# A change to a kernel

A Trainium2 kernel in Tile. Each change is traced through the code before it is run; then its result is given, and at the end why.

## The inputs

From the reference program:

~~~python
D_MODEL = 2048
BATCH = 1
SEQ = 256
DEPTH = 1
GRID_W = 64
HEAD_DIM = 128
N_HEADS = D_MODEL // HEAD_DIM
N_HEADS_NA = N_HEADS // 4
N_HEADS_DIL = N_HEADS - N_HEADS_NA
W_NA = N_HEADS_NA * HEAD_DIM
W_DIL = N_HEADS_DIL * HEAD_DIM
NA_ROWS = 8
NA_COLS = 16
NA_QCOLS = 16
NA_KCOLS = NA_QCOLS + NA_COLS
DIL_PAIRS = ((128, 1), (512, 4), (2048, 16))
D_FF = 5632
PLE_DIM = 256
ROPE_THETA = 10000.0
EPS = 1e-6
NEG = -1e30
kernel_name = "hymba_style_na_dilated_macaron_encoder"
_drawn_inputs = setup_inputs
def setup_inputs(seed: int = 0) -> dict:
    key = jax.random.key(seed)
    ks = jax.random.split(key, 24)
    D = D_MODEL
    f32 = jnp.float32
    def nrm(k, shape, scale):
        return jax.random.normal(k, shape, f32) * scale
    def gain(k):
        return 1.0 + 0.05 * jax.random.normal(k, (DEPTH, D), f32)
    return {
        "x": nrm(ks[0], (BATCH, SEQ, D), 1.0),
        "p": nrm(ks[1], (DEPTH, BATCH, SEQ, PLE_DIM), 1.0),
        "ffn1_pre_g": gain(ks[2]),
        "ffn1_w_gate": nrm(ks[3], (DEPTH, D, D_FF), D ** -0.5),
        "ffn1_w_up": nrm(ks[4], (DEPTH, D, D_FF), D ** -0.5),
        "ffn1_w_down": nrm(ks[5], (DEPTH, D_FF, D), D_FF ** -0.5),
        "ffn1_post_g": gain(ks[6]),
        "mix_pre_g": gain(ks[7]),
        "w_qkv": nrm(ks[8], (DEPTH, D, 3 * D), D ** -0.5),
        "na_rpb": nrm(ks[9], (DEPTH, N_HEADS_NA, 2 * NA_ROWS - 1, 2 * NA_COLS - 1), 0.1),
        "out_g": gain(ks[10]),
        "w_o": nrm(ks[11], (DEPTH, D, D), D ** -0.5),
        "mix_post_g": gain(ks[12]),
        "ffn2_pre_g": gain(ks[13]),
        "ffn2_w_gate": nrm(ks[14], (DEPTH, D, D_FF), D ** -0.5),
        "ffn2_w_up": nrm(ks[15], (DEPTH, D, D_FF), D ** -0.5),
        "ffn2_w_down": nrm(ks[16], (DEPTH, D_FF, D), D_FF ** -0.5),
        "ffn2_post_g": gain(ks[17]),
        "ple_pre_g": gain(ks[18]),
        "w_ple_gate": nrm(ks[19], (DEPTH, D, D), D ** -0.5),
        "w_ple_proj": nrm(ks[20], (DEPTH, PLE_DIM, D), PLE_DIM ** -0.5),
        "ple_post_g": gain(ks[21]),
    }
def setup_inputs(seed=0):
    import zlib
    import numpy as np
    out = dict(_drawn_inputs(seed))
    spreads = {}
    factors = {'ffn2_pre_g': 2.84, 'ffn2_post_g': 4.12, 'ple_pre_g': 18.896, 'ple_post_g': 3.03}
    for name, (base, spread) in spreads.items():
        noise = np.random.default_rng([zlib.crc32(name.encode()), seed]).standard_normal(out[name].shape)
        drawn = base * np.exp(spread * noise) if base else spread * noise
        out[name] = __import__('jax').numpy.asarray(drawn.astype(out[name].dtype))
    for name, factor in factors.items():
        out[name] = (out[name] * factor).astype(out[name].dtype)
    return out
~~~

## The kernel

This version passes the check below.

~~~python
from contextlib import ExitStack
import concourse.bass as bass
import concourse.tile as tile
from concourse import mybir
from concourse.masks import make_identity
from concourse._compat import with_exitstack
F32 = mybir.dt.float32
F32R = mybir.dt.float32r
AF = mybir.ActivationFunctionType
ALU = mybir.AluOpType
AX = mybir.AxisListType
PSUM = bass.MemoryType.PSUM
P = 128
D = 2048
S = 256
NT = S // P
DFF = 5632
PLE = 256
HD = 128
GW = 64
NB = 512
KB = NB // P
EPS = 1e-6
SUPER = 8
MID = 3
ROWS = (0, 1, 2, 3, 8, 9, 10, 11), (4, 5, 6, 7, 12, 13, 14, 15)
RQ = len(ROWS[0])
BIG = 3.0e38
@with_exitstack
def encoder_layer(ctx: ExitStack, tc: tile.TileContext, a: dict, out: bass.AP):
    nc = tc.nc
    const = ctx.enter_context(tc.tile_pool(name="const", bufs=1))
    resid = ctx.enter_context(tc.tile_pool(name="resid", bufs=1))
    acts = ctx.enter_context(tc.tile_pool(name="acts", bufs=1))
    wpool = ctx.enter_context(tc.tile_pool(name="wpool", bufs=3))
    work = ctx.enter_context(tc.tile_pool(name="work", bufs=2))
    small = ctx.enter_context(tc.tile_pool(name="small", bufs=4))
    ps_acc = ctx.enter_context(tc.tile_pool(name="ps_acc", bufs=4, space=PSUM))
    ps_tr = ctx.enter_context(tc.tile_pool(name="ps_tr", bufs=2, space=PSUM))
    ps_o = ctx.enter_context(tc.tile_pool(name="ps_o", bufs=2, space=PSUM))
    small.tile([P, 16], F32, name="align", bufs=1)
    ident = const.tile([P, P], F32, name="ident")
    make_identity(nc, ident)
    mhalf = const.tile([P, 16], F32, name="mhalf")
    nc.gpsimd.memset(mhalf, -0.5)
    unread = const.tile([P, NB], mybir.dt.bfloat16, name="unread")
    nc.scalar.activation(mhalf[:, 15:], mhalf[:, :1], AF.Copy, scale=mhalf[:, :1])
    def new_raw(name="raw"):
        return wpool.tile([P, 2, NB], F32, name=name, tag="raw", bufs=4)
    def load_rows(w, r0, n, c0):
        raw = new_raw()
        rows_ = w[r0 : r0 + n * P, c0 : c0 + NB]
        raw_loads.append(nc.sync.dma_start(raw[:, :n], rows_.rearrange("(k p) n -> p k n", p=P)))
        return raw
    def split(raw):
        n, m = raw.shape[1:]
        wh = wpool.tile([P, 2, NB], F32R, name="wh", bufs=6)[:, :, :m]
        wl = wpool.tile([P, 2, NB], F32R, name="wl", bufs=6)[:, :, :m]
        splits[:] = [
            nc.scalar.copy(wh[:, :n], raw),
            nc.vector.tensor_tensor(wl[:, :n], raw, wh[:, :n].bitcast(F32), op=ALU.subtract),
        ]
        return [(wh[:, i], wl[:, i]) for i in range(n)]
    def load_parts(w, r0, nk, c0):
        parts = []
        for k0 in range(0, nk, 2):
            n = min(2, nk - k0)
            parts += split(load_rows(w, r0 + k0 * P, n, c0)[:, :n])
        return parts
    def mac(acc, xs, parts, first=False, last=False, low_last=False):
        if low_last:
            for i, ((xh, xl), (wh, wl)) in enumerate(zip(xs, parts)):
                nc.tensor.matmul(acc, xh, wh, start=first and i == 0, stop=False)
                nc.tensor.matmul(acc, xh, wl, start=False, stop=False)
            for i, ((xh, xl), (wh, wl)) in enumerate(zip(xs, parts)):
                nc.tensor.matmul(acc, xl, wh, start=False, stop=last and i == len(parts) - 1)
            return
        for i, ((xh, xl), (wh, wl)) in enumerate(zip(xs, parts)):
            lead, tail = first and i == 0, last and i == len(parts) - 1
            nc.tensor.matmul(acc, xh, wh, start=lead, stop=False, skip_group_check=True)
            nc.tensor.matmul(acc, xl, wh, start=False, stop=False, skip_group_check=True)
            nc.tensor.matmul(acc, xh, wl, start=False, stop=tail, skip_group_check=True)
    def of_tile(lhs, t):
        tok = slice(t * P, (t + 1) * P)
        return [(hi[:, tok], lo[:, tok]) for hi, lo in lhs]
    later, raw_loads, splits, ffn_pool, sums_pool = [], [], [], [None], [None]
    block_order = []
    def block_tile(i, shape, name, dtype=F32):
        return ffn_pool[0].tile(shape, dtype, name=name, tag=f"raw_b{block_order[i]}", bufs=1)
    def product(
        acc, lhs, w, r0, c0, first=True, last=True, steps=None, ahead=None, mid=None, jobs=True, low_last=False
    ):
        nk = len(lhs)
        s0 = 0
        for n in steps or [nk % SUPER] * (nk % SUPER > 0) + [SUPER] * (nk // SUPER):
            if ahead is not None:
                ahead(s0)
            parts = load_parts(w, r0 + s0 * P, n, c0)
            for t in range(NT):
                xs = of_tile(lhs[s0 : s0 + n], t)
                lead, tail = first and s0 == 0, last and s0 + n == nk
                cut = n - MID if mid is not None and t == NT - 1 and s0 + n == nk else 0
                if cut > 0:
                    mac(acc[t], xs[:cut], parts[:cut], first=lead)
                    lead = False
                if mid is not None and t == NT - 1 and s0 + n == nk:
                    mid()
                cut = max(cut, 0)
                mac(acc[t], xs[cut:], parts[cut:], first=lead, last=tail, low_last=low_last)
            s0 += n
            if jobs:
                run_later()
    def halves(lhs, a_, b_):
        n = len(lhs) // 2
        for r0 in range(0, n, KB):
            both = [(acc, load_parts(w, r0 * P, KB, c0)) for acc, w, c0 in (a_, b_)]
            for t in range(NT):
                xs = of_tile(lhs[r0 : r0 + KB], t)
                for acc, parts in both:
                    mac(acc[t], xs, parts, first=r0 == 0, low_last=True)
        run_later()
        for acc, w, c0 in (a_, b_):
            product(acc, lhs[n:], w, n * P, c0, first=False, steps=[KB, KB], low_last=True)
    def run_later():
        for job in later:
            job()
        later.clear()
    def pair_product(lhs, sums, wa, ca, wb, cb, fill, apart):
        def bank(name):
            return ps_acc.tile([P, NB], F32, name=f"pair_{name}", tag="acc")
        rq = RQ - 2 * apart
        rows1, rows2 = ([lhs[k] for k in ks[:rq]] for ks in ROWS)
        a11, a12, a22 = of_tile(rows1, 0), of_tile(rows2, 0), of_tile(rows2, 1)
        s1, s2, s3, s4 = (x[:rq] for x in sums)
        def spans(step):
            for k0, k1 in ((0, KB), (KB, rq)):
                for k in range(k0, k1, step):
                    yield k, min(k + step, k1)
        def weight_rows(w, j, c, k0, k1):
            r0 = ROWS[j][k0] * P
            return w[r0 : r0 + (k1 - k0) * P, c : c + NB].rearrange("(k p) n -> p k n", p=P)
        def blocks(w, j, c, i):
            raw = block_tile(i, [P, RQ, NB], "raw_b")
            for k0, k1 in spans(KB):
                raw_loads.append(nc.sync.dma_start(raw[:, k0:k1], weight_rows(w, j, c, k0, k1)))
            return raw
        def add_rows(raw, w, j, c):
            for k0, k1 in spans(2):
                nc.gpsimd.dma_start(raw[:, k0:k1], weight_rows(w, j, c, k0, k1), accum_op=ALU.add)
        def split_rows(raw):
            return sum((split(raw[:, k : min(k + 2, rq)]) for k in range(0, rq, 2)), [])
        def add(x, y):
            n = 2 if apart else 4
            for k in range(0, rq, n):
                j = slice(k, min(k + n, rq))
                nc.vector.tensor_tensor(x[:, j], x[:, j], y[:, j], op=ALU.add)
        def combine(out_, x, y, op):
            nc.vector.tensor_tensor(out_, x, y, op=op)
        def copied(name, x):
            t = ffn_pool[0].tile([P, NB], F32, name=name, tag="part", bufs=3)
            nc.scalar.copy(t, x)
            return t
        def rest(w, c, accs_, i, first=False):
            ks = [x[i] for x in ROWS]
            raw = new_raw()
            rows_ = w[:, c : c + NB].rearrange("(k p) n -> p k n", p=P)
            raw_loads.append(nc.sync.dma_start(raw, rows_[:, ks[0] : ks[1] + 1 : ks[1] - ks[0]]))
            parts = split(raw)
            for t, acc in accs_:
                mac(acc, of_tile([lhs[k] for k in ks], t), parts, first=first)
        if apart:
            g0, g1, u0, u1 = (bank(x) for x in ("g0", "g1", "u0", "u1"))
            rest(wb, cb, [(1, u1), (0, u0)], RQ - 1, first=True)
            run_later()
            ra1, rb2 = blocks(wa, 0, ca, 0), blocks(wb, 1, cb, 1)
            mac(g1, a11, split_rows(ra1), first=True)
            p1 = copied("p1", g1)
            add_rows(ra1, wb, 0, cb)
            mac(u0, s4, split_rows(rb2))
            rest(wb, cb, [(1, u1), (0, u0)], RQ - 2)
            fill()
            mac(g0, s1, split_rows(ra1), first=True)
            p5 = copied("p5", g0)
            add(ra1, rb2)
            add_rows(rb2, wb, 0, cb)
            fill()
            ra2 = blocks(wa, 1, ca, 2)
        else:
            ra1 = blocks(wa, 0, ca, 0)
            g0, g1 = bank("g0"), bank("g1")
            mac(g0, a11, split_rows(ra1), first=True)
            nc.scalar.copy(g1, g0)
            add_rows(ra1, wb, 0, cb)
            run_later()
            ra2 = blocks(wa, 1, ca, 1)
            fill()
            mac(g0, a12, split_rows(ra2))
            rb2 = blocks(wb, 1, cb, 2)
            u0, u1 = bank("u0"), bank("u1")
            mac(u0, s1, split_rows(ra1), first=True)
            nc.scalar.copy(u1, u0)
            add(ra1, rb2)
            fill()
            mac(u0, s4, split_rows(rb2))
            add_rows(rb2, wb, 0, cb)
            fill()
        mac(g1, s2, split_rows(ra1))
        t4 = ra1 if apart else ra2
        add(t4, ra2 if apart else ra1)
        u0_ = copied("u0_s", g1)
        if apart:
            combine(u0_, u0_, p5, ALU.subtract)
        combine(u0_, u0, u0_, ALU.subtract)
        fill()
        mac(g1, s3, split_rows(rb2))
        if apart:
            u1_ = p5
            combine(u1_, u1_, g1, ALU.subtract)
            combine(u1_, u1, u1_, ALU.add)
            mac(g0, a12, split_rows(ra2), first=True)
        else:
            u1_ = copied("u1_s", g1)
            combine(u1_, u1, u1_, ALU.subtract)
        mac(g1, a22, split_rows(t4))
        if apart:
            rest(wa, ca, [(0, g0), (1, g1)], RQ - 2)
            rest(wa, ca, [(0, g0), (1, g1)], RQ - 1)
            combine(p1, g0, p1, ALU.add)
            g0 = p1
            fill()
        block_order[:] = [block_order[i] for i in ((1, 2, 0) if apart else (0, 2, 1))]
        return (g0, g1), (u0_, u1_)
    def accs(name):
        return [ps_acc.tile([P, NB], F32, name=f"{name}{t}", tag="acc") for t in range(NT)]
    def gain(pool, g, c0, name, tag, bufs):
        t = pool.tile([P, NB], F32, name=name, tag=tag, bufs=bufs)
        nc.sync.dma_start(t, bass.AP(tensor=g.tensor, offset=g.offset + c0, ap=[[0, P], [1, NB]]))
        return t
    def rsqrt_mean(v, n, scale):
        m = small.tile([P, 1], F32, name="m")
        r = small.tile([P, 1], F32, name="r", bufs=12)
        c = scale * scale
        nc.vector.tensor_reduce(m, v, axis=AX.X, op=ALU.add)
        nc.vector.tensor_scalar(m, m, c / n, c * EPS, op0=ALU.mult, op1=ALU.add)
        nc.gpsimd.tensor_tensor(r, m, mhalf[:, :1], op=ALU.pow)
        return r
    def squares(x, acc_col):
        nc.scalar.activation(unread, x, AF.Square, accum_out=acc_col)
    def transposed_split(x, hi, lo, t, g=None, pool=work, tag="sq", bufs=2):
        tr = ps_tr.tile([P, KB, P], F32, name="tr", tag="tr")
        for k in range(KB):
            nc.tensor.transpose(tr[:, k], x[:, k * P : (k + 1) * P], ident)
        tok = slice(t * P, (t + 1) * P)
        if g is not None:
            y = pool.tile([P, KB, P], F32, name="y_g", tag=tag, bufs=bufs)
            nc.vector.tensor_tensor(y, tr, g.unsqueeze(2).broadcast_to([P, KB, P]), op=ALU.mult)
            tr = y
        nc.scalar.copy(hi[:, :, tok], tr)
        nc.vector.tensor_tensor(lo[:, :, tok], tr, hi[:, :, tok].bitcast(F32), op=ALU.subtract)
        return tr
    def token_sums(*parts):
        n_all = sum(p_[0].shape[1] for p_ in parts)
        hi = resid.tile([P, 2, 2, n_all, P], F32R, name="sums_h", tag="h")
        lo = sums_pool[0].tile([P, 2, 2, n_all, P], F32R, name="sums_l", tag="sums_l", bufs=1)
        k0 = 0
        for a11, a12, a21, a22 in parts:
            n = a11.shape[1]
            y = [work.tile([P, 2, 2, P], F32, name="y_s", tag="sq")[:, :, :n] for _ in range(2)]
            nc.vector.tensor_tensor(y[0][:, 0], a21, a22, op=ALU.subtract)
            nc.vector.tensor_tensor(y[0][:, 1], y[0][:, 0], a11, op=ALU.subtract)
            nc.vector.tensor_tensor(y[1][:, 0], a11, a21, op=ALU.subtract)
            nc.vector.tensor_tensor(y[1][:, 1], a12, y[0][:, 1], op=ALU.add)
            for i in range(2):
                hi_, lo_ = (x[:, i, :, k0 : k0 + n] for x in (hi, lo))
                nc.scalar.copy(hi_, y[i])
                nc.vector.tensor_tensor(lo_, y[i], hi_.bitcast(F32), op=ALU.subtract)
            k0 += n
        return [
            [(hi[:, i, j, k], lo[:, i, j, k]) for k in range(n_all)]
            for i in range(2)
            for j in range(2)
        ]
    def new_split(pool, name, bufs):
        hi = pool.tile([P, KB, S], F32R, name=f"{name}_h", tag=f"{name}_h", bufs=bufs)
        lo = pool.tile([P, KB, S], F32R, name=f"{name}_l", tag=f"{name}_l", bufs=bufs)
        return hi, lo
    def rows(blocks):
        return [(hi[:, k], lo[:, k]) for hi, lo in blocks for k in range(KB)]
    dram = ctx.enter_context(tc.tile_pool(name="dram", bufs=1, space=bass.MemoryType.DRAM))
    h_kept = dram.tile([P, NT, D], F32, name="h_kept")
    stream = [None]
    def load_stream(src):
        h = stream[0] = resid.tile([P, NT, D], F32, name="h", tag="h")
        for t in range(NT):
            nc.sync.dma_start(h[:, t], src(t))
    row_g = const.tile([P, 5, D // P], F32, name="row_g")
    nc.sync.dma_start(row_g, a["row_gT"].rearrange("p (i k) -> p i k", i=5))
    xT = a["xT"].rearrange("(k p) s -> p k s", p=P)
    x_blocks = [new_split(acts, "u", D // NB) for _ in range(D // NB)]
    x_first, x_kept = [], []
    def load_x(k):
        if k % 2:
            return
        hi, lo = (u[:, k % KB : k % KB + 2] for u in x_blocks[k // KB])
        if k == 0:
            x_kept.append(block_tile(2, [P, RQ, 2, S], "xb"))
        xb = x_kept[0][:, k // 2]
        nc.sync.dma_start(xb, xT[:, k : k + 2])
        for i in range(2):
            g = row_g[:, 0, k + i : k + i + 1]
            nc.scalar.activation(hi[:, i], xb[:, i], AF.Copy, scale=g)
            nc.vector.scalar_tensor_tensor(
                lo[:, i], xb[:, i], g, hi[:, i].bitcast(F32), op0=ALU.mult, op1=ALU.subtract
            )
        x_first.append(xb)
    def load_h(k):
        t = k // KB - 1
        if not 0 <= t < NT:
            return
        xr = [new_raw() for _ in range(2)]
        with tc.issue_after(raw_loads[-1].ins):
            for i in range(2):
                rows_ = a["x"][t * P : (t + 1) * P, i * 2 * NB : (i + 1) * 2 * NB]
                nc.sync.dma_start(xr[i], rows_.rearrange("p (b n) -> p b n", n=NB))
        x_factors.append(prenorm_factor([xr[b // 2][:, b % 2] for b in range(D // NB)]))
    x_factors = []
    def prenorm_factor(x):
        ss = small.tile([P, D // NB], F32, name="ssh")
        for b in range(D // NB):
            squares(x[b], ss[:, b : b + 1])
        return rsqrt_mean(ss, D, 1.0)
    last_f = {}
    def residual(fg, ssf, scale, blocks, rs, g, sums=None, y_pool=None):
        blocks += [new_split(acts, "u", D // NB) for _ in range(D // NB)]
        r, y0 = [], []
        h = stream[0]
        for b0 in range(0, D // NB, 2):
            for t in range(NT):
                if b0 == 0:
                    r.append(rsqrt_mean(ssf[t], D, scale))
                for b in range(b0, b0 + 2):
                    cols = slice(b * NB, (b + 1) * NB)
                    fg_t = last_f.pop(t) if b == D // NB - 1 and t in last_f else fg[:, t, cols]
                    nc.vector.scalar_tensor_tensor(
                        h[:, t, cols], fg_t, r[t], h[:, t, cols], op0=ALU.mult, op1=ALU.add
                    )
                    y = transposed_split(
                        h[:, t, cols], *blocks[b], t, g[:, b * KB : (b + 1) * KB],
                        **(dict(pool=y_pool, tag="y0", bufs=8) if y_pool is not None else {}),
                    )
                    y0.append(y)
                if sums is not None and b0:
                    nc.gpsimd.dma_start(h_kept[:, t], h[:, t])
                yield
        later.append(
            lambda: rs.extend(
                prenorm_factor([h[:, t, b * NB : (b + 1) * NB] for b in range(D // NB)]) for t in range(NT)
            )
        )
        if sums is not None:
            later.append(
                lambda: sums.extend(
                    token_sums(
                        *([y[:, i : i + 2] for y in y0[j : j + 4]] for j in (0, 4) for i in (0, 2)),
                    )
                )
            )
    def square_sums():
        return [small.tile([P, D // NB], F32, name="ssf") for _ in range(NT)]
    def swiglu(pool, f, ssf, res, blocks, rs, sums, w_gate, w_up, w_down, g_post, src):
        lhs = rows(blocks)
        ffn_pool[0] = pool
        block_order[:] = 1, 2, 0
        def gated(x, t):
            y = work.tile([P, NB], F32, name="gs", tag="sq")
            nc.scalar.activation(y, x, AF.Silu, scale=rs[t])
            return y
        def open_down(b, pool_=ps_o, tag="o"):
            acc = open_[b] = [pool_.tile([P, NB], F32, name=f"down{t}", tag=tag) for t in range(NT)]
            if b in begun:
                for t in range(NT):
                    nc.scalar.copy(acc[t], f[:, t, b * NB : (b + 1) * NB])
        def scaled_out(b, t, acc, gp):
            f_t = f[:, t, b * NB : (b + 1) * NB]
            squares(acc, ssf[t][:, b : b + 1])
            if b == D // NB - 1:
                f_t = last_f[t] = pool.tile([P, NB], F32, name="fg", tag="part", bufs=3)
            nc.vector.tensor_tensor(f_t, acc, gp, op=ALU.mult)
        def down(nb, b, hid, first=True, last=True, **bank):
            if first:
                open_down(b, **bank)
            acc = open_[b]
            first = first and b not in begun
            parts = load_parts(w_down, nb * NB, KB, b * NB)
            for t in range(NT):
                mac(acc[t], of_tile(rows([hid]), t), parts, first=first, last=last)
                if last:
                    nc.scalar.copy(f[:, t, b * NB : (b + 1) * NB], acc[t])
            if last:
                begun.add(b)
        nbs, waiting, open_, left, begun = DFF // NB, [], {}, {}, set()
        def downs(nb, b, hid):
            steps = [] if b not in left else [lambda x=left.pop(b): down(x[0], b, x[1], last=False)]
            return steps + [lambda first=not steps: down(nb, b, hid, first=first)]
        def fill():
            if waiting and (job := waiting.pop(0)) is not None:
                job()
        for nb in range(nbs):
            c0 = nb * NB
            if True:
                if nb > 0:
                    gate, up = pair_product(lhs, sums, w_gate, c0, w_up, c0, fill, nb == 1)
                    if nb == nbs - 1:
                        load_stream(src)
                    gs = [gated(gate[t], t) for t in range(NT)]
                else:
                    gate, up = accs("gate"), accs("up")
                    if rs is None:
                        steps = [1, 1, 2, 4, 4, 4]
                        def ahead_gate(k):
                            for j in range(k, k + (4 if k >= KB else 1)):
                                load_x(j)
                        def ahead_up(k):
                            load_h(k)
                            if k == KB:
                                with tc.issue_after(splits[0].ins), tc.issue_after(splits[1].ins):
                                    for i, x in enumerate(x_first):
                                        g = row_g[:, 0, 2 * i : 2 * i + 2].unsqueeze(2).broadcast_to([P, 2, S])
                                        nc.vector.tensor_tensor(x, x, g, op=ALU.mult)
                                    half = [slice(t * P, (t + 1) * P) for t in range(NT)]
                                    xk = x_kept[0].rearrange("p i j s -> p (i j) s")
                                    sums[:] = token_sums(
                                        *(
                                            [xk[:, r0 : r0 + n, h_] for h_ in half for r0 in (i, j)]
                                            for i, j, n in ((0, 4, 2), (2, 6, 2), (8, 12, 2), (10, 14, 2))
                                        )
                                    )
                        product(gate, lhs, w_gate, 0, c0, steps=steps, ahead=ahead_gate)
                        product(up, lhs, w_up, 0, c0, steps=[4] * 4, ahead=ahead_up)
                        rs = x_factors
                        gs = [gated(gate[t], t) for t in range(NT)]
                    else:
                        halves(lhs, (gate, w_gate, c0), (up, w_up, c0))
                        gs = [gated(gate[t], t) for t in range(NT)]
                if nb < nbs - 1:
                    hid = new_split(pool, "hid", 2)
                else:
                    both = block_tile(0, [P, 2, KB, S], "hid_2", F32R)
                    hid = both[:, 0], both[:, 1]
                for t in range(NT):
                    y = up[t] if nb > 0 else pool.tile([P, NB], F32, name="hm", tag="part", bufs=3)
                    nc.vector.scalar_tensor_tensor(y, up[t], rs[t], gs[t], op0=ALU.mult, op1=ALU.mult)
                    later.append(lambda y=y, s_=hid, t=t: transposed_split(y, *s_, t))
            if nb < nbs - 1:
                now = (0, 1, 2) if nb == 0 else (3, 2) if nb % 2 else (0, 1)
                waiting = sum((downs(nb, b, hid) for b in now), [])
                if nb == 1: waiting.insert(1, None)
                left.update({b: (nb, hid) for b in range(D // NB) if b not in now})
        for b in (0, 1):
            down(left[b][0], b, left[b][1], last=False, **(dict(pool_=ps_acc, tag="acc") if b else {}))
            if b == 0:
                run_later()
        hrows = rows([hid])
        gains = block_tile(1, [P, D // NB, NB], "gains")
        nc.sync.dma_start(gains, bass.AP(tensor=g_post.tensor, offset=g_post.offset, ap=[[0, P], [NB, D // NB], [1, NB]]))
        for cols in ((0,), (1, 2, 3)):
            blocks_ = []
            for b in cols:
                gp = gains[:, b]
                if b > 1:
                    open_down(b, **(dict(pool_=ps_acc, tag="acc") if b == 2 else {}))
                blocks_.append((b, gp, open_[b], load_parts(w_down, nb * NB, KB, b * NB)))
            for t in range(NT):
                for b, gp, acc, parts in blocks_:
                    mac(acc[t], of_tile(hrows, t), parts, last=True)
                    scaled_out(b, t, acc[t], gp)
    def embedding_rows():
        p_raw = new_raw("p_raw")
        nc.sync.dma_start(p_raw[:, :, :S], a["pT"].rearrange("(k p) s -> p k s", p=P))
        return split(p_raw[:, :, :S])
    p_kept = dram.tile([P, NT * 2, NB], F32, name="p_kept")
    with tc.tile_pool(name="ffn1", bufs=2) as pool:
        f = pool.tile([P, NT, D], F32, name="f", bufs=1)
        sums_pool[0] = pool
        ssf, u_blocks, u_rs = square_sums(), [], []
        res = residual(f, ssf, 2.0, u_blocks, u_rs, row_g[:, 1])
        swiglu(
            pool, f, ssf, res, x_blocks, None, [],
            a["ffn1_w_gate"], a["ffn1_w_up"], a["ffn1_w_down"], a["ffn1_post_g"],
            lambda t: a["x"][t * P : (t + 1) * P],
        )
        p_rows, p_out = embedding_rows(), block_tile(2, [P, 2 * NT, NB], "pp_s")
        for b in range(2):
            acc = [ps_acc.tile([P, NB], F32, name=f"pp{t}", tag="acc") for t in range(NT)]
            product(acc, p_rows, a["w_ple_proj"], 0, b * NB, jobs=False)
            for t in range(NT):
                nc.scalar.copy(p_out[:, b * NT + t], acc[t])
                nc.gpsimd.dma_start(p_kept[:, b * NT + t], p_out[:, b * NT + t])
        list(res)
    rs = u_rs
    mix = ctx.enter_context(ExitStack())
    pool = mix.enter_context(tc.tile_pool(name="mix", bufs=1))
    with ExitStack() as att:
        mconst = att.enter_context(tc.tile_pool(name="mconst", bufs=1))
        attn = att.enter_context(tc.tile_pool(name="attn", bufs=1))
        dil_bias = mconst.tile([P, NT, S], F32, name="dil_bias")
        nc.sync.dma_start(dil_bias, a["dil_bias"].rearrange("(t p) k -> p t k", p=P))
        rope = mconst.tile([P, NT, 2, HD], F32, name="rope")
        nc.sync.dma_start(rope, a["rope"].rearrange("(t p) c d -> p t c d", p=P))
        lhs = rows(u_blocks)
        rq = []
        def query_factor():
            for t in range(NT):
                r = small.tile([P, 1], F32, name="rq", bufs=2)
                nc.vector.tensor_scalar(r, rs[t], HD**-0.5, 0.0, op0=ALU.mult, op1=ALU.add)
                rq.append(r)
        later.append(query_factor)
        def heads_transposed(acc, fac, rotate, name):
            hi, lo = (attn.tile([P, KB, S], F32R, name=f"{name}_{x}") for x in "hl")
            def turn(y, t):
                tr = ps_tr.tile([P, KB, P], F32, name="tr", tag="tr")
                for k in range(KB):
                    nc.tensor.transpose(tr[:, k], y[:, k].rearrange("p a d -> p (a d)"), ident)
                tok = slice(t * P, (t + 1) * P)
                nc.scalar.copy(hi[:, :, tok], tr)
                nc.vector.tensor_tensor(lo[:, :, tok], tr, hi[:, :, tok].bitcast(F32), op=ALU.subtract)
            for t in range(NT):
                y = attn.tile([P, KB, 2, HD // 2], F32, name="y", tag="y", bufs=2)
                src = acc[t].rearrange("p (h a d) -> p h a d", a=2, d=HD // 2)
                if rotate:
                    z = work.tile([P, KB, 2, HD // 2], F32, name="z", tag="sq")
                    cos = rope[:, t, 0].unsqueeze(1).broadcast_to([P, KB, HD])
                    nsin = rope[:, t, 1, : HD // 2].unsqueeze(1).broadcast_to([P, KB, HD // 2])
                    sin = rope[:, t, 1, HD // 2 :].unsqueeze(1).broadcast_to([P, KB, HD // 2])
                    nc.vector.scalar_tensor_tensor(
                        y.rearrange("p h a d -> p h (a d)"), acc[t].rearrange("p (h d) -> p h d", d=HD),
                        fac[t], cos, op0=ALU.mult, op1=ALU.mult,
                    )
                    nc.vector.scalar_tensor_tensor(
                        z[:, :, 0], src[:, :, 1], fac[t], nsin, op0=ALU.mult, op1=ALU.mult
                    )
                    nc.vector.scalar_tensor_tensor(
                        z[:, :, 1], src[:, :, 0], fac[t], sin, op0=ALU.mult, op1=ALU.mult
                    )
                    nc.vector.tensor_tensor(y, y, z, op=ALU.add)
                else:
                    nc.scalar.activation(y, src, AF.Copy, scale=fac[t])
                later.append(lambda y=y, t=t: turn(y, t))
            return hi, lo
        def attend(qT, kT, v, bias, o_split, g):
            for t in range(NT):
                tok = slice(t * P, (t + 1) * P)
                o = ps_o.tile([P, KB, HD], F32, name="o", tag="o")
                den = small.tile([P, KB], F32, name="den")
                for h0 in range(0, KB, 2):
                    sc = ps_tr.tile([P, 2, S], F32, name="sc", tag="tr")
                    pr = attn.tile([P, 2, S], F32, name="pr", bufs=2)
                    for j in range(2):
                        hh = h0 + j
                        for i, (x, y) in enumerate(((0, 0), (1, 0), (0, 1))):
                            nc.tensor.matmul(
                                sc[:, j], qT[x][:, hh, tok], kT[y][:, hh], start=i == 0, stop=i == 2
                            )
                    for j in range(2):
                        hh = h0 + j
                        sb = attn.tile([P, S], F32, name="sb", bufs=2)
                        nmax = small.tile([P, 1], F32, name="nmax")
                        nc.vector.tensor_tensor_reduce(
                            sb, sc[:, j], bias(t, hh), -1.0, BIG,
                            op0=ALU.add, op1=ALU.min, accum_out=nmax,
                        )
                        nc.scalar.activation(
                            pr[:, j], sb, AF.Exp, bias=nmax, scale=-1.0, accum_out=den[:, hh : hh + 1]
                        )
                    pt = ps_tr.tile([P, 2, NT, P], F32, name="pt", tag="tr")
                    for j in range(2):
                        for kt in range(NT):
                            nc.tensor.transpose(pt[:, j, kt], pr[:, j, kt * P : (kt + 1) * P], ident)
                    pts = attn.tile([P, 2, NT, P], F32, name="pts", bufs=2)
                    nc.scalar.copy(pts, pt)
                    for j in range(2):
                        hh = h0 + j
                        for kt in range(NT):
                            nc.tensor.matmul(
                                o[:, hh], pts[:, j, kt], v[:, kt, hh * HD : (hh + 1) * HD],
                                start=kt == 0, stop=kt == NT - 1,
                            )
                sq = work.tile([P, KB, HD], F32, name="sq", tag="sq")
                nc.scalar.activation(sq, o, AF.Square)
                ss = small.tile([P, KB], F32, name="sso")
                nc.vector.tensor_reduce(ss, sq, axis=AX.X, op=ALU.add)
                d2 = small.tile([P, KB], F32, name="d2")
                nc.vector.scalar_tensor_tensor(d2, den, HD * EPS, den, op0=ALU.mult, op1=ALU.mult)
                nc.vector.tensor_tensor(ss, ss, d2, op=ALU.add)
                nc.vector.tensor_scalar(ss, ss, 1.0 / HD, 0.0, op0=ALU.mult, op1=ALU.add)
                ro = small.tile([P, KB], F32, name="ro")
                nc.gpsimd.tensor_tensor(ro, ss, mhalf[:, :KB], op=ALU.pow)
                on = attn.tile([P, KB, HD], F32, name="on", bufs=2)
                nc.vector.tensor_tensor(
                    on, o, ro.unsqueeze(2).broadcast_to([P, KB, HD]), op=ALU.mult
                )
                on = on.rearrange("p h d -> p (h d)")
                later.append(lambda on=on, t=t: transposed_split(on, *o_split, t, g, pool=pool, tag="y0"))
        def masked_bias():
            na_mask = attn.tile([P, NT, S], F32, name="na_mask", tag="y", bufs=2)
            nc.sync.dma_start(na_mask, a["na_mask"].rearrange("(t p) k -> p t k", p=P))
            na_bias = [
                pool.tile([P, KB, S], F32, name="na_bias", tag=f"hid_{x}", bufs=4) for x in "hl"
            ]
            for t in range(NT):
                nc.sync.dma_start(na_bias[t], a["na_bias"][t * P : (t + 1) * P].rearrange("p (h k) -> p h k", h=KB))
                mask = na_mask[:, t].unsqueeze(1).broadcast_to([P, KB, S])
                nc.vector.tensor_tensor(na_bias[t], na_bias[t], mask, op=ALU.add)
            return na_bias
        w_na, w_dil = 4 * HD, 12 * HD
        o_blocks = []
        for g in range(4):
            if g == 0:
                c = (0, w_na, 2 * w_na)
            else:
                c = tuple(3 * w_na + i * w_dil + (g - 1) * NB for i in range(3))
            if g == 0:
                acc, acc_k = accs("q"), accs("k")
                halves(lhs, (acc, a["w_qkv"], c[0]), (acc_k, a["w_qkv"], c[1]))
                na_bias = masked_bias()
                qT = heads_transposed(acc, rq, g > 0, "qT")
                kT = heads_transposed(acc_k, rs, g > 0, "kT")
            else:
                acc = accs("q")
                product(acc, lhs, a["w_qkv"], 0, c[0])
                qT = heads_transposed(acc, rq, g > 0, "qT")
                acc = accs("k")
                product(acc, lhs, a["w_qkv"], 0, c[1])
                kT = heads_transposed(acc, rs, g > 0, "kT")
            acc = accs("v")
            product(acc, lhs, a["w_qkv"], 0, c[2])
            v = attn.tile([P, NT, NB], F32, name="v")
            for t in range(NT):
                nc.scalar.activation(v[:, t], acc[t], AF.Copy, scale=rs[t])
            o_split = new_split(pool, "hid", 4)
            if g == 0:
                bias = lambda t, hh: na_bias[t][:, hh]
            else:
                bias = lambda t, hh: dil_bias[:, t]
            attend(qT, kT, v, bias, o_split, row_g[:, 4, g * KB : (g + 1) * KB])
            o_blocks.append(o_split)
    lhs = rows(o_blocks)
    ffn2 = ctx.enter_context(ExitStack())
    f_pool = sums_pool[0] = ffn2.enter_context(tc.tile_pool(name="f2", bufs=1, side="right"))
    pool2 = mix.enter_context(tc.tile_pool(name="mix_f", bufs=1))
    f = f_pool.tile([P, NT, D], F32, name="f")
    ssf, u_blocks, u_sums, rs = square_sums(), [], [], []
    res = residual(f, ssf, 1.0, u_blocks, rs, row_g[:, 2], u_sums, pool2)
    early = 12
    def mix_out(b, acc, t, gp):
        squares(acc[t], ssf[t][:, b : b + 1])
        nc.vector.tensor_tensor(f[:, t, b * NB : (b + 1) * NB], acc[t], gp, op=ALU.mult)
    started = []
    for b in range(2):
        acc = accs("mo")
        product(acc, lhs[:early], a["w_o"], 0, b * NB, last=False, jobs=b > 0)
        started.append(acc)
    for b in range(D // NB):
        gp = gain(pool2, a["mix_post_g"], b * NB, "g_post", "gain", 2)
        acc = started[b] if b < 2 else accs("mo")
        def mid():
            mix_out(b, acc, 0, gp)
            if b == D // NB - 1:
                next(res)
        k0 = early if b < 2 else 0
        product(acc, lhs[k0:], a["w_o"], k0 * P, b * NB, first=k0 == 0, mid=mid)
        mix_out(b, acc, 1, gp)
    list(res)
    mix.close()
    with tc.tile_pool(name="ffn2", bufs=2) as pool:
        f = f_pool.tile([P, NT, D], F32, name="f")
        ssf, ple_blocks, ple_rs = square_sums(), [], []
        res = residual(f, ssf, 2.0, ple_blocks, ple_rs, row_g[:, 3])
        swiglu(
            pool, f, ssf, res, u_blocks, rs, u_sums,
            a["ffn2_w_gate"], a["ffn2_w_up"], a["ffn2_w_down"], a["ffn2_post_g"],
            lambda t: h_kept[:, t],
        )
        p_rows = embedding_rows()
        list(res)
    pool = ctx.enter_context(tc.tile_pool(name="ple", bufs=1))
    f_pool.tile([P, 120], F32, name="align")
    pp = []
    for n, pool_, tag in ((RQ, f_pool, "sums_l"), (NT * D // NB - RQ, pool, "pp")):
        y = pool_.tile([P, n, NB], F32, name="pp", tag=tag)
        pp += [y[:, i] for i in range(n)]
    for i in range(2 * NT):
        nc.sync.dma_start(pp[i], p_kept[:, i])
    for b in range(2, D // NB):
        acc = accs("pp")
        product(acc, p_rows, a["w_ple_proj"], 0, b * NB)
        for t in range(NT):
            nc.scalar.copy(pp[b * NT + t], acc[t])
    rs = ple_rs
    lhs = rows(ple_blocks)
    h = stream[0]
    z = pool.tile([P, NT, D], F32, name="z")
    ssz = square_sums()
    for b in range(D // NB):
        cols = slice(b * NB, (b + 1) * NB)
        gp = gain(pool, a["ple_post_g"], b * NB, "g_post", "gain", 2)
        if b < 2:
            if b == 0:
                pg = [accs("pg"), accs("pg")]
                halves(lhs, *((pg[i], a["w_ple_gate"], i * NB) for i in range(2)))
            acc = pg[b]
        else:
            acc = accs("pg")
            product(acc, lhs, a["w_ple_gate"], 0, b * NB)
        for t in range(NT):
            s = pool.tile([P, NB], F32, name="sig", bufs=2)
            nc.scalar.activation(s, acc[t], AF.Sigmoid, scale=rs[t])
            nc.vector.tensor_tensor(s, s, pp[b * NT + t], op=ALU.mult)
            squares(s, ssz[t][:, b : b + 1])
            nc.vector.tensor_tensor(z[:, t, cols], s, gp, op=ALU.mult)
    for t in range(NT):
        r = rsqrt_mean(ssz[t], D, 1.0)
        for b in range(D // NB):
            cols = slice(b * NB, (b + 1) * NB)
            nc.vector.scalar_tensor_tensor(
                z[:, t, cols], z[:, t, cols], r, h[:, t, cols], op0=ALU.mult, op1=ALU.add
            )
            nc.sync.dma_start(out[t * P : (t + 1) * P, cols], z[:, t, cols])
def _shape_constants():
    import numpy as np
    inv = np.float32(10000.0) ** (-np.arange(0, HD, 2, dtype=np.float32) / np.float32(HD))
    ang = np.arange(S, dtype=np.float32)[:, None] * inv.astype(np.float32)[None, :]
    cos, sin = np.cos(ang).astype(np.float32), np.sin(ang).astype(np.float32)
    rope = np.stack([cos, cos, -sin, sin], axis=1).reshape(S, 2, HD)
    i, j = np.arange(S)[:, None], np.arange(S)[None, :]
    count = np.zeros((S, S), np.int64)
    for window, dil in ((128, 1), (512, 4), (2048, 16)):
        reach = window // (2 * dil)
        count += ((i - j) % dil == 0) & (np.abs(i // dil - j // dil) <= reach)
    dil_bias = np.where(count > 0, np.log(np.maximum(count, 1)), -1e30).astype(np.float32)
    qc, kc = np.arange(S)[:, None] % GW, np.arange(S)[None, :] % GW
    q0 = np.clip(qc - 8, 0, GW - 16)
    na_mask = np.where((kc >= q0) & (kc < q0 + 16), 0.0, -1e30).astype(np.float32)
    return {"rope": rope, "dil_bias": dil_bias, "na_mask": na_mask}
def _bias_rows(rpb):
    import numpy as np
    i, j = np.arange(S)[:, None], np.arange(S)[None, :]
    dr = j // GW - i // GW + 7
    dc = np.clip(j % GW - i % GW + 15, 0, 30)
    return rpb[:, dr, dc].transpose(1, 0, 2).reshape(S, -1)
_WEIGHTS = [
    "ffn1_w_gate", "ffn1_w_up", "ffn1_w_down", "w_qkv", "w_o",
    "ffn2_w_gate", "ffn2_w_up", "ffn2_w_down", "w_ple_gate", "w_ple_proj",
]
_ROW_GAINS = ["ffn1_pre_g", "mix_pre_g", "ffn2_pre_g", "ple_pre_g", "out_g"]
_GAINS = ["ffn1_post_g", "mix_post_g", "ffn2_post_g", "ple_post_g"]
def kernel(**inputs):
    import numpy as np
    import concourse.bacc as bacc
    from concourse.bass_utils import run_bass_kernel_spmd
    x = np.asarray(inputs["x"])[0]
    arrays = {
        "x": x,
        "xT": x.T,
        "pT": np.asarray(inputs["p"])[0, 0].T,
        "row_gT": np.concatenate(
            [np.asarray(inputs[n])[0].reshape(D // P, P).T for n in _ROW_GAINS], axis=1
        ),
        "na_bias": _bias_rows(np.asarray(inputs["na_rpb"])[0]),
    }
    for name in _WEIGHTS + _GAINS:
        arrays[name] = np.asarray(inputs[name])[0]
    arrays.update(_shape_constants())
    arrays = {k: np.ascontiguousarray(v) for k, v in arrays.items()}
    nc = bacc.Bacc("TRN2", target_bir_lowering=False, num_devices=1, dynamic_dma_scratch_size=2048)
    aps = {
        k: nc.dram_tensor(f"in_{k}", v.shape, mybir.dt.from_np(v.dtype), kind="ExternalInput").ap()
        for k, v in arrays.items()
    }
    out = nc.dram_tensor("out", (S, D), F32, kind="ExternalOutput").ap()
    with tile.TileContext(nc) as tc:
        encoder_layer(tc, aps, out)
    r = run_bass_kernel_spmd(nc, [{f"in_{k}": v for k, v in arrays.items()}], core_ids=[0])
    return r.results[0]["out"].reshape(1, S, D)
~~~

## The check

Each version is built for the chip and then run in the instruction-level simulator with its race detector on. The run must end, and the outputs must be finite and agree with the reference within bounds. A version can fail by a data race, a semaphore race, a deadlock, NaN or inf, wrong values, a read of memory that it has not written, or a refusal by the build. The simulator fills memory that was never written with NaN and refuses most reads of bytes that still belong to an earlier tile. Tile gives a tile its slot at its first write; tiles of one tag take their slots in the order in which the code first writes them, while other ready work may be reordered; a deadlock over slots is found when the kernel is built.

## Change 1, to the kernel above

~~~diff
--- before.py
+++ after.py
@@ -260,8 +260,12 @@
         return tr
     def token_sums(*parts):
         n_all = sum(p_[0].shape[1] for p_ in parts)
-        hi = resid.tile([P, 2, 2, n_all, P], F32R, name="sums_h", tag="h")
-        lo = sums_pool[0].tile([P, 2, 2, n_all, P], F32R, name="sums_l", tag="sums_l", bufs=1)
+        if 2 * n_all <= KB * 2:
+            both = resid.tile([P, 2, 2, 2, n_all, P], F32R, name="sums_m", tag="h")
+            hi, lo = both[:, 0], both[:, 1]
+        else:
+            hi = resid.tile([P, 2, 2, n_all, P], F32R, name="sums_h", tag="h")
+            lo = sums_pool[0].tile([P, 2, 2, n_all, P], F32R, name="sums_l", tag="sums_l", bufs=1)
         k0 = 0
         for a11, a12, a21, a22 in parts:
             n = a11.shape[1]
@@ -330,7 +334,7 @@
             squares(x[b], ss[:, b : b + 1])
         return rsqrt_mean(ss, D, 1.0)
     last_f = {}
-    def residual(fg, ssf, scale, blocks, rs, g, sums=None, y_pool=None):
+    def residual(fg, ssf, scale, blocks, rs, g, sums=None, y_pool=None, keep=False):
         blocks += [new_split(acts, "u", D // NB) for _ in range(D // NB)]
         r, y0 = [], []
         h = stream[0]
@@ -349,7 +353,7 @@
                         **(dict(pool=y_pool, tag="y0", bufs=8) if y_pool is not None else {}),
                     )
                     y0.append(y)
-                if sums is not None and b0:
+                if (keep or sums is not None) and b0:
                     nc.gpsimd.dma_start(h_kept[:, t], h[:, t])
                 yield
         later.append(
@@ -483,7 +487,7 @@
         f = pool.tile([P, NT, D], F32, name="f", bufs=1)
         sums_pool[0] = pool
         ssf, u_blocks, u_rs = square_sums(), [], []
-        res = residual(f, ssf, 2.0, u_blocks, u_rs, row_g[:, 1])
+        res = residual(f, ssf, 2.0, u_blocks, u_rs, row_g[:, 1], keep=True)
         swiglu(
             pool, f, ssf, res, x_blocks, None, [],
             a["ffn1_w_gate"], a["ffn1_w_up"], a["ffn1_w_down"], a["ffn1_post_g"],
@@ -595,12 +599,12 @@
                 nc.vector.tensor_scalar(ss, ss, 1.0 / HD, 0.0, op0=ALU.mult, op1=ALU.add)
                 ro = small.tile([P, KB], F32, name="ro")
                 nc.gpsimd.tensor_tensor(ro, ss, mhalf[:, :KB], op=ALU.pow)
-                on = attn.tile([P, KB, HD], F32, name="on", bufs=2)
+                on = attn.tile([P, KB, HD], F32, name="on", bufs=1)
                 nc.vector.tensor_tensor(
                     on, o, ro.unsqueeze(2).broadcast_to([P, KB, HD]), op=ALU.mult
                 )
                 on = on.rearrange("p h d -> p (h d)")
-                later.append(lambda on=on, t=t: transposed_split(on, *o_split, t, g, pool=pool, tag="y0"))
+                later.append(lambda on=on, t=t: transposed_split(on, *o_split, t, g, pool=pool, tag="y0", bufs=1))
         def masked_bias():
             na_mask = attn.tile([P, NT, S], F32, name="na_mask", tag="y", bufs=2)
             nc.sync.dma_start(na_mask, a["na_mask"].rearrange("(t p) k -> p t k", p=P))
@@ -612,6 +616,64 @@
                 mask = na_mask[:, t].unsqueeze(1).broadcast_to([P, KB, S])
                 nc.vector.tensor_tensor(na_bias[t], na_bias[t], mask, op=ALU.add)
             return na_bias
+        def feature_sums():
+            y = [pool.tile([P, KB, S], F32, name="y_u", tag="hid_h", bufs=4) for _ in range(2)]
+            for x, (hi, lo) in zip(y, u_blocks):
+                nc.vector.tensor_tensor(x, hi.bitcast(F32), lo.bitcast(F32), op=ALU.add)
+            half = [slice(t * P, (t + 1) * P) for t in range(NT)]
+            return token_sums(*([x[:, i : i + 2, h_] for h_ in half for x in y] for i in (0, 2)))
+        def pair_heads(sums, w, ca, cb, between):
+            def bank(name):
+                return ps_acc.tile([P, NB], F32, name=name, tag="acc")
+            def rows_of(j, c, k0=0, n=KB):
+                r0 = (j * KB + k0) * P
+                return w[r0 : r0 + n * P, c : c + NB].rearrange("(k p) n -> p k n", p=P)
+            def block(j, c):
+                raw = attn.tile([P, KB, NB], F32, name="raw_b", bufs=3)
+                raw_loads.append(nc.sync.dma_start(raw, rows_of(j, c)))
+                return raw
+            def add_rows(raw, j, c):
+                for k in range(0, KB, 2):
+                    nc.gpsimd.dma_start(raw[:, k : k + 2], rows_of(j, c, k, 2), accum_op=ALU.add)
+            def split_rows(raw):
+                return split(raw[:, :2]) + split(raw[:, 2:])
+            def output(x, y):
+                t = attn.tile([P, NB], F32, name="pair_s", bufs=2)
+                nc.scalar.copy(t, y)
+                nc.vector.tensor_tensor(t, x, t, op=ALU.subtract)
+                return t
+            a11, a12, a22 = of_tile(lhs[:KB], 0), of_tile(lhs[KB : 2 * KB], 0), of_tile(lhs[KB : 2 * KB], 1)
+            s1, s2, s3, s4 = sums
+            ra1 = block(0, ca)
+            g0, g1 = bank("q0"), bank("q1")
+            mac(g0, a11, split_rows(ra1), first=True)
+            nc.scalar.copy(g1, g0)
+            add_rows(ra1, 0, cb)
+            ra2, rb2 = block(1, ca), block(1, cb)
+            between()
+            mac(g0, a12, split_rows(ra2))
+            u0, u1 = bank("k0"), bank("k1")
+            mac(u0, s1, split_rows(ra1), first=True)
+            nc.scalar.copy(u1, u0)
+            nc.vector.tensor_tensor(ra1, ra1, rb2, op=ALU.add)
+            mac(u0, s4, split_rows(rb2))
+            add_rows(rb2, 0, cb)
+            product((u0, u1), lhs[2 * KB :], w, 2 * KB * P, cb, first=False, steps=[KB, KB])
+            mac(g1, s2, split_rows(ra1))
+            nc.vector.tensor_tensor(ra2, ra2, ra1, op=ALU.add)
+            k0 = output(u0, g1)
+            mac(g1, s3, split_rows(rb2))
+            k1 = output(u1, g1)
+            product((g0, g1), lhs[2 * KB :], w, 2 * KB * P, ca, first=False, steps=[KB, KB])
+            mac(g1, a22, split_rows(ra2))
+            return (g0, g1), (k0, k1)
+        def values(c0):
+            acc = accs("v")
+            product(acc, lhs, a["w_qkv"], 0, c0)
+            v = attn.tile([P, NT, NB], F32, name="v")
+            for t in range(NT):
+                nc.scalar.activation(v[:, t], acc[t], AF.Copy, scale=rs[t])
+            return v
         w_na, w_dil = 4 * HD, 12 * HD
         o_blocks = []
         for g in range(4):
@@ -626,17 +688,16 @@
                 qT = heads_transposed(acc, rq, g > 0, "qT")
                 kT = heads_transposed(acc_k, rs, g > 0, "kT")
             else:
-                acc = accs("q")
-                product(acc, lhs, a["w_qkv"], 0, c[0])
-                qT = heads_transposed(acc, rq, g > 0, "qT")
-                acc = accs("k")
-                product(acc, lhs, a["w_qkv"], 0, c[1])
-                kT = heads_transposed(acc, rs, g > 0, "kT")
-            acc = accs("v")
-            product(acc, lhs, a["w_qkv"], 0, c[2])
-            v = attn.tile([P, NT, NB], F32, name="v")
-            for t in range(NT):
-                nc.scalar.activation(v[:, t], acc[t], AF.Copy, scale=rs[t])
+                out_ = []
+                def value():
+                    out_.append(values(c[2]))
+                acc, acc_k = pair_heads(u_sums, a["w_qkv"], c[0], c[1], value)
+                kT = heads_transposed(acc_k, rs, True, "kT")
+                qT = heads_transposed(acc, rq, True, "qT")
+                v = out_[0]
+            if g == 0:
+                v = values(c[2])
+                u_sums = feature_sums()
             o_split = new_split(pool, "hid", 4)
             if g == 0:
                 bias = lambda t, hh: na_bias[t][:, hh]
@@ -644,6 +705,7 @@
                 bias = lambda t, hh: dil_bias[:, t]
             attend(qT, kT, v, bias, o_split, row_g[:, 4, g * KB : (g + 1) * KB])
             o_blocks.append(o_split)
+    load_stream(lambda t: h_kept[:, t])
     lhs = rows(o_blocks)
     ffn2 = ctx.enter_context(ExitStack())
     f_pool = sums_pool[0] = ffn2.enter_context(tc.tile_pool(name="f2", bufs=1, side="right"))
~~~

### Trace

1. The hunks in order.
 - `token_sums`: for `n_all <= 4`, one tile `both` under resid tag "h" replaces `sums_h` and `sums_l`.
 - `residual`: a `keep` flag widens the condition on the store to `h_kept`.
 - ffn1 call: passes `keep=True`.
 - `attend`: `on` goes to `bufs=1`, and the deferred `transposed_split` uses tag "y0" with `bufs=1`.
 - New functions `feature_sums` (two `y_u` tiles, tag "hid_h"), `pair_heads` (tags `raw_b` x3 and `pair_s` x2, four "acc" banks) and `values`.
 - Group loop: for g > 0, q and k come from `pair_heads`, with v computed in the middle. For g = 0, `values` and `feature_sums` follow the heads.
 - `load_stream` from `h_kept` after the groups.

2. Size of `both`. `feature_sums` gives two parts of width 2, so `n_all` = 4. The tile is 2*2*2*4*128*4 = 16384 bytes, and h is 2*2048*4 = 16384. The feed-forward sums have `n_all` = 8 and 16 > 8, so they keep the old branch. `sums_pool[0]`, which points at the closed ffn1 pool, is not touched in the new branch.

3. Is h still needed when `both` takes its slot? The deferred `prenorm_factor` job reading h runs at `run_later()` inside `halves` for g = 0, ahead of `feature_sums`. The store `nc.gpsimd.dma_start(h_kept[:, t], h[:, t])` comes at b0 = 2, after all four column blocks of that t. h is complete when stored, and `load_stream` brings it back before the mix residual, whose body reads `stream[0]` only at its first `next`. The second store to `h_kept` depends on data computed from that load.

4. SBUF total during attention, in bytes per partition.
 - const 1920, resid 16384, acts 32768, wpool 65536, work 4096, small 1536: 122240.
 - mix: 16384 + 16384 + 2048 = 34816. mconst: 4096.
 - attn: qT/kT 16384, y 4096, pr 4096, sb 2048, pts 4096, on 2048, v 4096, raw_b 24576, pair_s 4096: 65536.
 - Sum 226688. The same count for ffn1 is 122240 + 104448 = 226688, so the new peak equals one the passing kernel already has.

5. Tag "hid_h", four slots. First writes run na_bias, y_u, y_u, o0, o1, o2, o3. The first three die with group 0's work, so o1 to o3 have slots.

6. Does `on` with one slot lock? The write for t = 1 needs the transposes of t = 0's `on`, which are deferred. Those need only a "tr" bank, "y0" and `o_split`; none depends on t = 1's `on`, and other ready work may be moved ahead. No cycle shows here.

7. Algebra of `pair_heads`. With X = b11+b12 and S = a21-a22, k0 = S·X + (a12+S-a11)b22 - a11b11 - (S-a11)(X+b22) = a11b12 + a12b22, which is correct. The remaining eight row blocks enter u0 and u1 before `output`, and enter g0 and g1 only after both `output` calls have copied g1. The `of_tile` rows match the order of the sums.

8. Bits in banks seeded by `nc.scalar.copy(g1, g0)`. The Trainium skill's PSUM page says ScalarE writes leave has_written alone and that a matmul without the first flag adds where the bit is set. All four "acc" banks had full 512-column matmuls earlier, so the bits are set and the seed is added to. Bank order is q0, q1, v, v, k0, k1; the v banks free after the `values` activations.

9. Who writes qT and kT before `attend` reads them? `heads_transposed` creates hi and lo, but writes them only in `turn`, queued by `later.append(lambda y=y, t=t: turn(y, t))`. The queue is emptied by `run_later()`, called in `product` and `halves`, and in `pair_product` when the feed-forward runs.
 - g = 0: both heads are queued, then `v = values(c[2])` calls `product`. The four turns are emitted, and `attend` reads written tiles.
 - g = 1: `pair_heads` calls `between()`, so `values` and its `run_later()` come before any head of g = 1 is queued. The later two `product` calls are also inside `pair_heads`. After it returns come `kT = heads_transposed(acc_k, rs, True, "kT")`, `qT = heads_transposed(...)`, `v = out_[0]`, `new_split` and `attend(...)`.

10. Could a call between those lines flush the queue? `new_split` only makes tiles. `attend` itself contains only `later.append`. `mac` does not call `run_later`. The removed block had `product(acc, lhs, a["w_qkv"], 0, c[2])` after both heads, and that was the flush. Nothing in the new branch takes its place.

11. Consequence at g = 1, t = 0, h0 = 0: `nc.tensor.matmul(sc[:, j], qT[x][:, hh, tok], kT[y][:, hh], ...)` reads fresh tiles of g = 1 that have had no write. Their turns are emitted only in g = 2's `values`, behind these reads. Tile gives a slot at first write, so the operands have no written bytes; any bytes at that place would be group 0's. Groups 2 and 3 repeat the pattern, group 3's turns coming out only in the w_o product with b = 1.

12. A second effect: four y tiles are queued on tag "y" with `bufs=2`. The first q write needs k's first turn, whose "tr" bank comes after the score tiles of `attend`. A slot cycle might therefore be reported, but it rests on the same missing flush, and the unwritten read is already plain when `attend` is traced.

13. Weighing: space, algebra, bits and h handling hold. The read of qT and kT in group 1 before any write is certain on every schedule. The forecast is a refused read of unwritten memory, with a slot deadlock at build as the less likely face of the same fault.

Verdict before the run: it reads memory that it has not written, or goes out of bounds (chance of passing: 4 in 100).

### Result

The version read memory that it had not written, or went out of bounds.

~~~text
RuntimeError: Attempt to read data for sbuf tensor qT_h_6982 (id: 1274) accessed memory that's potentially conflicting with
  - qT_h_6141 (line 523, id: 1106)
~~~

## Trying a fix

Steps 9 to 11 found this fault. The message's reader, qT_h_6982, is a later `qT` tile without its turns; its bytes still belong to qT_h_6141, the earlier tile made at line 523. The repair must emit the queued turns before `attend`, at the group loop.

~~~diff
--- before.py
+++ after.py
@@ -694,5 +694,7 @@
                 acc, acc_k = pair_heads(u_sums, a["w_qkv"], c[0], c[1], value)
                 kT = heads_transposed(acc_k, rs, True, "kT")
+                run_later()
                 qT = heads_transposed(acc, rq, True, "qT")
+                run_later()
                 v = out_[0]
             if g == 0:
~~~

All four turns of groups 1 to 3 now precede their `attend`. Each flush leaves at most two `y` tiles waiting, which fits `bufs=2`, and adds no space. The previous group's `on` jobs are already emitted inside `values`, so the turns' banks and slots should free without a cycle. What remains is a fault the refused read hid: the seeded banks, or the numeric bounds of the combined key products. The algebra recounts correctly, so a pass is likely. Chance of passing: 85 in 100.

The patched version passed the check.

The pass confirms that emitting the queued turns before `attend` removes the refused read; the patched version was not run on a chip. It cures the fault and keeps every part of the change. The flush between the two heads is more than the refused read needs, since group 0 queues both heads before one flush. No other printed place needs mending.

## Why change 1 failed

The rule comes from the code and the message: a deferred write must be emitted before the read of its tile. Before the change, for g > 0, the k product flushed q's turns and the v product flushed k's. A chip would be harmed: by the code's order the matmuls would take other bytes, likely group 0's heads in group 1, and give wrong attention (not run).

The trace in hindsight. Steps 9 to 11 decided it.

Step 10 is partly false: of `product(acc, lhs, a["w_qkv"], 0, c[2])` it says "that was the flush". For `qT` the flush was the removed k product, with `c[1]`, which ran after q's heads were queued; the v product flushed only `kT`.

Step 9's list of callers leaves out the `run_later()` that `swiglu` calls itself after `down` at b = 0; it is not on the attention path, so the conclusion stands.

Step 12's slot cycle on tag "y" was not reported; the failing version got through the build and met a refused read. The patched version queues only two of those tiles before each flush in groups 1 to 3, so its pass does not test that cycle.

That pass also bears out steps 4, 6, 7 and 8 in the build and simulator: that the space counted at 226688 bytes fits, the single `on` slot, the algebra and the seeded banks. For the seeded banks on a chip, the argument remains the skill's written-bits rule.

To carry over. When a change reorders calls that also flush a queue of deferred writes, list for each queued write the flush that now emits it, and check that it comes before the first read of that tile.
